# A change to a kernel

A Trainium2 kernel in Tile. Each change is traced through the code before it is run; then its result is given, and at the end why.

## The inputs

From the reference program:

~~~python
D_MODEL = 1024
BATCH = 1
SEQ = 128
DEPTH = 1
DEC_BATCH = 1
DEC_SEQ = 1024
PAST_LEN = 128
GRID_W = 64
MIX_WIDTH = D_MODEL
LRU_WIDTH = MIX_WIDTH // 2
LRU_BLOCKS = 8
LRU_BLOCK_W = LRU_WIDTH // LRU_BLOCKS
LRU_CONV_WIDTH = 4
LRU_CONV_PAD_LEFT = 2
LRU_C = 8.0
RET_WIDTH = MIX_WIDTH - LRU_WIDTH
RET_HEADS = 4
RET_HEAD_DIM = RET_WIDTH // RET_HEADS
RET_CHUNK = 128
IN_WIDTH = 2 * LRU_WIDTH + 4 * RET_WIDTH
FFN_HIDDEN = ((8 * D_MODEL // 3 + 127) // 128) * 128
FFN_CONV_WIDTH = 3
N_MOD = 6
EPS = 1e-6
kernel_name = 'hymba_rglru_retention_convffn_dit_step'
~~~

The reference program's inputs, by name, type and shape:

~~~text
x_prompt: float32 [1, 128, 1024]
x_sample: float32 [1, 1024, 1024]
state_lru_fw: float32 [1, 1, 512]
state_lru_bw: float32 [1, 1, 512]
state_ret_fw: float32 [1, 1, 4, 128, 128]
state_ret_bw: float32 [1, 1, 4, 128, 128]
c: float32 [1, 1024]
c_ctx: float32 [1024]
norm1_w: float32 [1, 1024]
w_mod: float32 [1, 1024, 6144]
b_mod: float32 [1, 6144]
w_in: float32 [1, 1024, 3072]
lru_conv_w: float32 [1, 4, 512]
lru_conv_b: float32 [1, 512]
lru_wa_fw: float32 [1, 8, 64, 64]
lru_ba_fw: float32 [1, 512]
lru_wx_fw: float32 [1, 8, 64, 64]
lru_bx_fw: float32 [1, 512]
lru_lambda_fw: float32 [1, 512]
lru_wa_bw: float32 [1, 8, 64, 64]
lru_ba_bw: float32 [1, 512]
lru_wx_bw: float32 [1, 8, 64, 64]
lru_bx_bw: float32 [1, 512]
lru_lambda_bw: float32 [1, 512]
ret_decay_fw: float32 [1, 4]
ret_decay_bw: float32 [1, 4]
ret_gn_w: float32 [1, 512]
w_out: float32 [1, 1024, 1024]
norm2_w: float32 [1, 1024]
ffn_w_gate: float32 [1, 1024, 2816]
ffn_w_up: float32 [1, 1024, 2816]
ffn_conv_w: float32 [1, 3, 3, 2816]
ffn_conv_b: float32 [1, 2816]
ffn_w_down: float32 [1, 2816, 1024]
final_norm_w: float32 [1024]
~~~

## The kernel

This version passes the check below. Parts that the changes do not touch are left out, as marked.

~~~python
import numpy as np
import concourse.bass as bass
import concourse.tile as tile
from concourse import mybir
F32 = mybir.dt.float32
F32R = mybir.dt.float32r
BF16 = mybir.dt.bfloat16
AF = mybir.ActivationFunctionType
ALU = mybir.AluOpType
MUL, ADD, SUB = ALU.mult, ALU.add, ALU.subtract
D = 1024
T = 1152
NB = 3
BW = 384
NT = 9
KD = 8
LW = 512
FH = 2816
NF = 22
EPS = 1e-6
U = T
HW = U + 16
P_N1, P_N2, P_CW, P_CB, P_GB, P_LAM, P_H0, P_GN = 0, 8, 16, 32, 36, 52, 385, 68
P_BM, P_FW, P_FB, P_NE, P_DL, P_C, P_BG = 72, 104, 302, 324, 352, 353, 369
NP = 393
SEQ = ('c1 m0 p0 x0 h0 m1 x1 h1 m2 x2 w1 c0 m3 x3 m4 x4 w2 m5 x5 l0 m6 x6 w3 p1 m7 x7 | '
       'y0 s0 t1 y1 s1 t2 l1 y2 s2 t3 y3 s3 t4 y4 s4 t5 y5 s5 t6 y6 s6 t7 y7 s7 t8 t0')
WARM, NU, CD = 4, 14, 1
PIN0 = True
PIN1 = False
PINH = True
PINS = False
G0 = 0
ND = (0, 6)
CPIN = ()
M0 = 9
FB = (6, 0, 1)
EXTRA = ((4, 'l', 0), (20, 'g', 0))
PA, PB = (), ()
PINL = True
PRE = (10, 300, 100)
PM = [(m, k) for m in (1, 2, 3) for k in range(0, 8, 2)]
TORD = (1, 2, 3, 0, 4, 5, 6, 7, 8)
ORDER = ("R0 L0 R0 L0 R0 L0 R0 R0 R1 L1 L0 R1 R0 L1 L1 R1 R1 R1 R1 L2 "
         "R2 L1 R2 L2 R2 R3 L2 R2 R2 R2 R3 L3 R3 R3 L3 R3 L3 R3 L2 L3")
FIRST = (0, 12, 16, 8)
class Rot:
    def __init__(self, views):
        self.v, self.i = views, -1
    def __call__(self):
        self.i += 1
        return self.v[self.i % len(self.v)]
def body(tc, I, O):
    nc = tc.nc
    V, S, G, PE, Q = nc.vector, nc.scalar, nc.gpsimd, nc.tensor, nc.sync
    from contextlib import ExitStack
    ctx = ExitStack()
    with ctx:
        cp_ = ctx.enter_context(tc.tile_pool(name="cst", bufs=1))
        wp = ctx.enter_context(tc.tile_pool(name="wp", bufs=1))
        hp = ctx.enter_context(tc.tile_pool(name="hp", bufs=16))
        pp = ctx.enter_context(tc.tile_pool(name="pp", bufs=1, space=bass.MemoryType.PSUM))
        dp = ctx.enter_context(tc.tile_pool(name="dp", bufs=1, space=bass.MemoryType.DRAM))
        ps = pp.tile([128, 8, 512], F32, name="ps")
        ysc = dp.tile([NT, KD, 128, 128], F32, name="ysc")
        x2sc = dp.tile([NT, 128, D], F32, name="x2sc")
        rvec = dp.tile([2, 4, 128], F32, name="rvec")
        tvec = dp.tile([4, 256], F32, name="tvec")
        mrow = dp.tile([2, 2, D], F32, name="mrow")
        def new(n):
            uid[0] += 1
            return cp_.tile([128, n], F32, name="c%d" % uid[0])
        uid = [0]
        ident, par = new(128), new(NP)
        Ac2, Bc2 = new(16), new(16)
        stat, mh = new(32), new(8)
        nlru, b1c, gcol = new(8), new(16), new(16)
        def wr():
            return wp.tile([128, 1024], F32, name="wr", tag="wr", bufs=4)
        def wh():
            return wp.tile([128, 1024], F32R, name="wh", tag="wh", bufs=3)
        def wl():
            return wp.tile([128, 1024], F32R, name="wl", tag="wl", bufs=3)
        def wg():
            return wp.tile([128, 1024], F32, name="wg", tag="g", bufs=2)
        def wt():
            return wp.tile([128, 1024], F32, name="wt", tag="wt", bufs=2)
        def ht_(n=U, dt=F32R, name="h", h0=0):
            return hp.tile([128, HW], dt, name=name, tag="h")[:, h0:h0 + n]
        pj = tc.tile_pool(name="pj", bufs=1)
        pq = pj.__enter__()
        def u_(name, n=U, dt=F32):
            return pq.tile([128, n], dt, name=name, tag="u", bufs=NU)
        def t_(name, n, bufs):
            return pq.tile([128, n], F32, name=name, tag=name, bufs=bufs)
        Ac1, Bc1, rcol, ecol, negsp, halfsp, mc = (
            t_(n, w, 1) for n, w in (("Ac1", 16), ("Bc1", 16), ("rcol", 28), ("ecol", 28), ("negsp", 8), ("halfsp", 8), ("mc", 64)))
        def pc(o, n=1):
            return par[:, o:o + n]
        hh = [ht_(U + 2, name="hh", h0=HW - U - 2) for _ in range(KD)]
        hl = [ht_(U + 2, name="hl", h0=HW - U - 2) for _ in range(KD)]
        def b3(v):
            return v.rearrange("p (b n) -> p b n", b=NB)
        def psg(b0):
            return ps[:, b0:b0 + NB, 0:BW]
        gb = Rot([0, 3])
        sbk = Rot([6, 7])
        def mm(out, l, r, start, stop):
            PE.matmul(out, l, r, start=start, stop=stop, skip_group_check=True)
        after, last_load = None, [None]
        def prep(src, n=1024, new=None):
            with tc.high_priority(offset=PREP):
                raw, h, l = (a()[:, :n] for a in new or (wr, wh, wl))
                with tc.issue_after(after) if after else ExitStack():
                    last_load[0] = Q.dma_start(raw, src)
                S.activation(h, raw, AF.Copy)
                G.tensor_tensor(l, raw, h.bitcast(F32), SUB)
            return h, l
        def cols(b, shift):
            return slice(b * BW, (b + 1) * BW) if not shift else slice(0 if b == 0 else 2 + b * BW, 2 + (b + 1) * BW)
        def gemm_T(b0, w, xh, xl, shift=False):
            h, l = (a.rearrange("p (k m) -> p k m", m=128) for a in w)
            nk = len(xh)
            for k in range(nk):
                for i, (a, x) in enumerate(((h, xh), (h, xl), (l, xh))):
                    for b in range(NB):
                        o = slice(2 if shift and b else 0, BW + 2 if shift else BW)
                        mm(ps[:, b0 + b, o], a[:, k, :], x[k][:, cols(b, shift)],
                           k == 0 and i == 0, k == nk - 1 and i == 2)
        def mj():
            return pq.tile([128, D], BF16, name="mj")
        def order():
            return tc.issue_after(after) if after else ExitStack()
        def crow_load(c):
            with order():
                ld = Q.dma_start(crow[c], I["crow"][:, c * D:(c + 1) * D].to_broadcast([128, D]))
            S.activation(crow[c], crow[c], AF.Silu)
            return ld
        xs, xb, msc, msh = {}, {}, {}, {}
        def x_load(k):
            xs[k] = u_("xs")[:, BW:]
            with order():
                return Q.dma_start(xs[k], I["xt"][k, :, BW:])
        def y_load(k):
            xb[k] = t_(*YT[k])
            with order():
                return Q.dma_start(xb[k], I["xt"][k, :, :BW])
        def mod_load(k):
            msc[k] = wg() if k % 2 else wr()
            with order():
                return Q.dma_start(msc[k], I["wm"][0, k])
        def shift_load(k):
            msh[k] = wr()
            with order():
                return Q.dma_start(msh[k], I["wms"][k])
        def tok_load(t):
            raw = wg()
            with order():
                ld = Q.dma_start(raw, I["x"][t * 128:(t + 1) * 128])
            S.activation(raw, raw, AF.Square, accum_out=stat[:, t:t + 1])
            return ld
        def par_load(i):
            with order():
                return Q.dma_start(ident, I["ident"]) if i else Q.dma_start(par, I["par"])
        YT = [(n, BW, c) for n, c in (("kb", 2), ("qf", 1), ("qb", 1), ("am", 1), ("kb", 2), ("qf", 1), ("qb", 1), ("am", 1))]
        crow = [wt() for c in range(2)]
# ... lines 167 to 170 left out
        for _ in range(WARM):
# ... lines 172 to 175 left out
        PREP = 0
        wf, wf0, wx = [], [], []
        def wf_load(p, v=slice(0, D)):
            if v.start == 0:
                wf0.append(u_("wraw")[:, :D])
            with order():
                return Q.dma_start(wf0[p][:, v], I["wfirst"][p, :, v])
        def half_load(i):
            return wf_load(0, slice(i * 512, (i + 1) * 512))
        def wf_prep(k):
            p, v = k // 2, slice(k % 2 * 512, (k % 2 + 1) * 512)
            if k % 2 == 0:
                wf.append((wh(), wl()) if p < 3 else (u_("wf", D, F32R), u_("wf", D, F32R)))
            h, l = (a[:, v] for a in wf[p])
            S.activation(h, wf0[p][:, v], AF.Copy)
            tc.keep_in_program_order(V.tensor_tensor(l, wf0[p][:, v], h.bitcast(F32), SUB))
        def wl_load(i):
            raw = wr()
            wx.append(raw)
            with order():
                return Q.dma_start(raw, I["win"][EXTRA[i][0]])
        def wx_prep(i):
            h, l = u_("wf", D, F32R), u_("wf", D, F32R)
            wf.append((h, l))
            S.activation(h, wx[i], AF.Copy)
            tc.keep_in_program_order(V.tensor_tensor(l, wx[i], h.bitcast(F32), SUB))
        def loads(seq):
            nonlocal after
            for a in seq.split():
                ld = {"w": wf_load, "m": mod_load, "s": shift_load, "x": x_load, "y": y_load, "c": crow_load,
                      "p": par_load, "l": wl_load, "h": half_load, "t": tok_load}[a[0]](int(a[1])) or last_load[0]
                after = ld.ins
# ... lines 208 to 233 left out
        def cond(v, k):
            return v.rearrange("p (c k) -> p c k", c=2)[:, :, k]
        def mod_dot(dst, k, raw, rows, junk, pin=False, cs=(1, 0), pool=()):
            for c in cs:
                if c in pool:
                    G.tensor_tensor(raw, raw, rows[c], MUL)
                    S.activation(raw, raw, AF.Copy, accum_out=dst[:, 8 * c + k:8 * c + k + 1])
                    continue
                i = V.scalar_tensor_tensor(junk if c == 1 else raw, raw, 1.0, rows[c], MUL, MUL,
                                           accum_out=dst[:, 8 * c + k:8 * c + k + 1])
                if pin and c == cs[0]:
                    tc.keep_in_program_order(i)
# ... lines 246 to 249 left out
        SS = u_("ss")
        def scale(k, c, pin=False):
            mod_dot(Ac1, k, msc[k], crow, mj(), pin, cs=(c,), pool=(0,) if k in PA else ())
            a = Ac1[:, 8 * c + k:8 * c + k + 1]
            S.activation(a, a, AF.Identity, bias=nb[:, k:k + 1], scale=pc(P_N1 + k))
        def shift(k):
            mod_dot(Bc1, k, msh[k], crow, mj(), pool=(0,) if k in PB else ())
            sh, bm = cond(Bc1, k), pc(P_BM + 8 + k)
            S.activation(hh[k][:, 0:2], sh, AF.Identity, bias=bm)
            V.scalar_tensor_tensor(hl[k][:, 0:2], sh, bm, hh[k][:, 0:2].bitcast(F32), ADD, SUB)
        def modulate(k, c, src, lo, hi, pin=False):
            sc = Ac1[:, 8 * c + k:8 * c + k + 1]
            h = hh[k][:, 2 + lo:2 + hi]
            S.activation(h, src, AF.Copy, scale=sc)
            i = V.scalar_tensor_tensor(hl[k][:, 2 + lo:2 + hi], src, sc, h.bitcast(F32), MUL, SUB)
            if pin:
                tc.keep_in_program_order(i)
        def norm(blks, b):
# ... lines 268 to 277 left out
            S.activation(r.rearrange("p (b n) -> p b n", b=n), ps[:, b:b + n, 0:BW], AF.Copy)
        def m_const(i, kind, c, src):
            d = mc[:, 2 * i:2 * i + 2]
            S.activation(d, src, AF.Copy, scale=128.0 ** -0.5 if kind == "k" else 1.0)
            if kind != "x":
                return [d]
            e = mc[:, 48 + 2 * c:50 + 2 * c]
            V.tensor_scalar(e, d, pc(P_CW + 8 + c), pc(P_CB + c), MUL, ADD)
            return [e, d]
        def m_func(kind, c):
            f = {"l": AF.Gelu_apprx_tanh, "g": AF.Silu}.get(kind, AF.Identity)
            sc = 128.0 ** -0.5 if kind == "k" else 1.0
            return ((f, pc(P_CW + 8 + c)), (f, 1.0)) if kind == "x" else ((f, sc),)
        def m_finish(kind, c, dst, cs, pin=False):
            for e, (d, (f, sc)) in enumerate(zip(dst, m_func(kind, c))):
                for n, v in enumerate((slice(0, 128), slice(128, T))):
                    i = S.activation(d[:, v], dst[-1][:, v], f, bias=cs[e][:, n:n + 1], scale=sc)
                    if pin:
                        tc.keep_in_program_order(i)
        def w_first(j, k):
            if j >= 4:
                return [v[:, k * 128:(k + 1) * 128] for v in wf[j]]
            return [v.rearrange("p (k j m) -> p k j m", k=2, j=4)[:, k % 2, j] for v in wf[k // 2]]
        def part(k, js, blks, bank, by_tile):
            prod = [(j, i, w, x) for j in js for i, (w, x) in enumerate(zip((0, 0, 1), (hh, hl, hh)))]
            prod = [p + (blk,) for p in (prod if by_tile else sorted(prod, key=lambda q: q[1])) for blk in blks]
            for j, i, w, x, blk in sorted(prod, key=lambda q: (q[1], q[4])) if k == 0 and len(blks) == 2 else prod:
                mm(ps[:, bank(j, blk), 2 if blk else 0:BW + 2], w_first(j, k)[w], x[k][:, cols(blk, True)],
                   k == 0 and i == 0, k == KD - 1 and i == 2)
        def sample(k):
            for lo, hi in ((BW, 2 * BW), (2 * BW, T)) if k == 0 else ((BW, T),):
                modulate(k, 1, xs[k][:, lo - BW:hi - BW], lo, hi, PINH)
        def block0(k):
            modulate(k, 0, xb[k][:, 0:128], 0, 128)
            modulate(k, 1, xb[k][:, 128:], 128, BW)
            shift(k)
# ... lines 314 to 331 left out
        FK = tuple(zip(FIRST, "xkvq", (0,) * 4)) + EXTRA
        def raw_out(i, b):
            S.activation(early[i][-1][:, BW:].rearrange("p (b n) -> p b n", b=2), ps[:, b:b + 2, 2:BW + 2], AF.Copy)
# ... lines 335 to 367 left out
        for _ in range(G0):
# ... lines 369 to 381 left out
        def mtile(i, kind, c):
# ... lines 383 to 393 left out
            return dst
        def mod_bg(m, k, dst, rows, junk, raw, pin=False):
            with tc.issue_after(after) if after and m < 4 else ExitStack():
                Q.dma_start(raw, I["wm"][m, k])
            mod_dot(dst, k, raw, rows, junk, pin, pool=(0,) if (m, k) in PM else ())
        def mod_gate(g, grow):
            for c in range(2):
                v = gcol[:, 8 * c:8 * c + 8]
                V.tensor_tensor(v, v, pc(P_BG + 8 * g, 8), ADD)
            b = sbk()
            PE.transpose(ps[0:16, b, 0:128], gcol, ident)
            S.activation(grow[0:16, 0:128], ps[0:16, b, 0:128], AF.Copy)
            Q.dma_start(mrow[g].rearrange("c (k n) -> (c k) n", n=128), grow[0:16, 0:128])
# ... lines 407 to 417 left out
        def lru(c):
# ... lines 419 to 429 left out
            gw = [a.rearrange("p (g m) -> p g m", m=128) for a in wgt]
            def gate(i, dst):
                g = gb()
                gemm_T(g, (gw[0][:, i, :], gw[1][:, i, :]), [xh], [xl])
                S.activation(b3(dst), psg(g), AF.Sigmoid, bias=pc(P_GB + 4 * i + c))
# ... lines 435 to 470 left out
        def ret(h):
            RK, = mtile(12 + h, "k", h)
            yield
            RV, = mtile(16 + h, "v", h)
            yield
            RVN, RSB, RSF = (u_(n) for n in ("rvn", "rsb", "rsf"))
# ... lines 477 to 485 left out
            SB, SF = (v[:, 0:1024].rearrange("p (c e) -> p c e", e=128) for v in (RSB, RSF))
# ... lines 487 to 526 left out
            RQ, = mtile(8 + h, "q", h)
            yield
            RG, = mtile(20 + h, "g", h)
            yield
            for blk in range(3):
# ... lines 532 to 542 left out
                for i in range(3):
                    t = 3 * blk + i
                    c = t - 1
                    o = ps[:, bo, i * 128:(i + 1) * 128]
                    mm(o, tl(am, i), tl(RVN, t), True, c < 0)
                    if c >= 0:
                        mm(o, tl(qb, i), SB[:, c], False, False)
                        mm(o, tl(qf, i), SF[:, c], False, True)
                on = t_("kb", BW, 2)
                bnst, bnag, gsc = t_("bnst", 18, 2), t_("bnag", 6, 2), t_("gsc", 8, 2)
# ... lines 553 to 557 left out
                var, rstd = gsc[:, 0:3], gsc[:, 3:6]
                V.tensor_scalar(var, ag[:, :, 1], EPS, None, ADD)
                G.tensor_tensor(rstd, var, mh[:, 0:3], ALU.pow)
                for i in range(3):
                    V.tensor_scalar(tl(on, i), ps[:, bo, i * 128:(i + 1) * 128], bnag[:, 2 * i:2 * i + 1],
                                    rstd[:, i:i + 1], SUB, MUL)
                b = sbk()
                for i in range(3):
                    PE.transpose(ps[:, b, i * 128:(i + 1) * 128], tl(on, i), ident)
                sl = slice(blk * BW, (blk + 1) * BW)
                V.scalar_tensor_tensor(RG[:, sl], ps[:, b, 0:BW], pc(P_GN + h), RG[:, sl], MUL, MUL)
                Q.dma_start(ysc[3 * blk:3 * blk + 3, 2 * h + 1].rearrange("t p i -> p t i"),
                            RG[:, sl].rearrange("p (t i) -> p t i", i=128))
            yield
        gens = {"LR"[i] + str(c): f(c) for c in range(4) for i, f in enumerate((lru, ret))}
        for i, g in enumerate(ORDER.split()):
            PREP = PRE[1] if i >= PRE[0] else PRE[2]
            next(gens[g])
            if i >= M0:
                mod_step()
        assert not todo
        Q.dma_start(O["nlru"], nlru)
        mod_gate(0, t_("so", 128, 1))
        g1 = [wg(), wg()]
        pj.__exit__(None, None, None)
        fp = ctx.enter_context(tc.tile_pool(name="fp", bufs=1))
        h2 = [fp.tile([128, KD, U], F32R, name="h2%d" % i) for i in range(2)]
        h2h, h2l = ([v[:, k, :] for k in range(KD)] for v in h2)
        woh = [ht_(D, name="woh") for _ in range(KD)]
        wol = [ht_(D, name="wol") for _ in range(KD)]
        Y = {}
        def y_load(t, part):
            if part == 0:
                Y[t] = (wh(), wl())
            y, (h, l) = wr(), Y[t]
            sl = slice(0, 768) if part == 0 else slice(768, 1024)
            ks = slice(0, 6) if part == 0 else slice(6, 8)
            Q.dma_start(y[:, sl].rearrange("p (k i) -> p k i", i=128), ysc[t, ks].rearrange("k p i -> p k i"))
            S.activation(h[:, sl], y[:, sl], AF.Copy)
            V.tensor_tensor(l[:, sl], y[:, sl], h[:, sl].bitcast(F32), SUB)
        def wo_prep(k):
            raw = wr()
            Q.dma_start(raw, I["wout"][k])
            S.activation(woh[k], raw, AF.Copy)
            G.tensor_tensor(wol[k], raw, woh[k].bitcast(F32), SUB)
        def nat(pair, xh, xl, w_h, w_l, first, last, hs=(0, 1)):
            for h in hs:
                for i, (a, w) in enumerate(((xh, w_h), (xh, w_l), (xl, w_h))):
                    mm(ps[:, pair + h, :], a, w[:, h * 512:(h + 1) * 512], first and i == 0, last and i == 2)
        def y_mm(t, k, pair):
            h, l = Y[t]
            sl = slice(k * 128, (k + 1) * 128)
            nat(pair, h[:, sl], l[:, sl], woh[k], wol[k], k == 0, k == KD - 1)
        def post(t, pair):
            xv = wr()
            Q.dma_start(xv, I["x"][t * 128:(t + 1) * 128])
            tm = wt()
            c = 0 if t == 0 else 1
            V.tensor_tensor(tm.rearrange("p (h n) -> p h n", h=2), ps[:, pair:pair + 2, :],
                            g1[c].rearrange("p (h n) -> p h n", h=2), MUL)
            V.tensor_tensor(xv, xv, tm, ADD)
            Q.dma_start(x2sc[t], xv)
            ss, rs = stat[:, t:t + 1], stat[:, 16 + t:17 + t]
            S.activation(tm, xv, AF.Square, accum_out=ss)
            V.tensor_scalar(ss, ss, 1.0 / D, EPS, MUL, ADD)
            G.tensor_tensor(rs, ss, mh[:, 0:1], ALU.pow)
            V.tensor_scalar(tm, xv, rs, None, MUL)
            ht = fp.tile([128, KD, 128], F32, name="ht", tag="ht")
            for q in range(2):
                b = sbk()
                for i in range(4):
                    k = 4 * q + i
                    PE.transpose(ps[:, b, i * 128:(i + 1) * 128], tm[:, k * 128:(k + 1) * 128], ident)
                for i in range(4):
                    k = 4 * q + i
                    S.activation(ht[:, k], ps[:, b, i * 128:(i + 1) * 128], AF.Identity,
                                 bias=Bc2[:, 8 * c + k:8 * c + k + 1], scale=Ac2[:, 8 * c + k:8 * c + k + 1])
            w = [v[:, :, t * 128:(t + 1) * 128] for v in h2]
            V.tensor_copy(w[0], ht)
            V.tensor_tensor(w[1], ht, w[0].bitcast(F32), SUB)
        pr = Rot([0, 2, 4])
        for c in range(2):
            Q.dma_start(g1[c], mrow[0, c:c + 1].to_broadcast([128, D]))
        pairs = {}
        for t in range(3):
            pairs[t] = pr()
            y_load(t, 0)
        for k in range(6):
            wo_prep(k)
            for t in range(3):
                y_mm(t, k, pairs[t])
        wo_prep(6)
        wo_prep(7)
        for t in range(3):
            y_load(t, 1)
            for k in (6, 7):
                y_mm(t, k, pairs[t])
            post(t, pairs[t])
        y_load(3, 0)
        for t in range(3, NT):
            p_ = pr()
            if t + 1 < NT:
                y_load(t + 1, 0)
            y_load(t, 1)
            for k in range(KD):
                y_mm(t, k, p_)
            post(t, p_)
        acc = [ht_(D, F32, "acc") for t in range(NT)]
        A = [(ht_(name="ah"), ht_(name="al")) for _ in range(2)]
        gr, cvs = ht_(dt=F32, name="gr"), [ht_(dt=F32, name="cva") for _ in range(2)]
        rs3 = lambda v: v[:, 128:].rearrange("p (r c) -> p r c", c=64)
        def ffn_gate(n):
            cva = cvs[n % 2]
            w = prep(I["wffn"][n, 0])
            g = 0
            gemm_T(g, w, h2h, h2l)
            S.activation(b3(cva), psg(g), AF.Identity, bias=pc(P_FB + n), scale=pc(P_FW + 9 * n + 4))
            S.activation(b3(gr), psg(g), AF.Copy)
            gs, cs = rs3(gr), rs3(cva)
            for j in range(9):
                dr, dc = j // 3 - 1, j % 3 - 1
                if dr == 0 and dc == 0:
                    continue
                wt = pc(P_FW + 9 * n + j)
                rl, rh, cl, ch = max(0, -dr), 16 - max(0, dr), max(0, -dc), 64 - max(0, dc)
                o = cs[:, rl:rh, cl:ch]
                i = V.scalar_tensor_tensor(o, gs[:, rl + dr:rh + dr, cl + dc:ch + dc], wt, o, MUL, ADD)
                if n in CPIN and j == 0:
                    tc.keep_in_program_order(i)
                if dr == 0:
                    o = cva[:, max(0, -dc):128 - max(0, dc)]
                    V.scalar_tensor_tensor(o, gr[:, max(0, dc):128 - max(0, -dc)], wt, o, MUL, ADD)
            S.activation(cva, cva, AF.Gelu_apprx_tanh)
        def ffn_up(n):
            cva = cvs[n % 2]
            w = prep(I["wffn"][n, 1])
            g = 3
            gemm_T(g, w, h2h, h2l)
            with tc.high_priority(offset=150):
                V.tensor_tensor(b3(cva), b3(cva), psg(g), MUL)
            ah, al = A[n % 2] if n < NF - 1 else (h2h[0], h2l[0])
            S.activation(ah, cva, AF.Copy)
            V.tensor_tensor(al, cva, ah.bitcast(F32), SUB)
            return ah, al
        pf = Rot([6, 3, 0, 6, 3, 6, 0, 6, 0])
        AA = {}
        def down_mm(t, pair, n, w, first, last, hs=(0, 1)):
            ah, al = AA[n]
            sl = slice(t * 128, (t + 1) * 128)
            nat(pair, ah[:, sl], al[:, sl], w[0], w[1], first, last, hs)
        def hv(v):
            return v.rearrange("p (h n) -> p h n", h=2)
        def ffn_down(n):
            w = prep(I["wdown"][n])
            for t in range(NT):
                pair = pf()
                down_mm(t, pair, n, w, True, True)
                if n == 0:
                    V.tensor_copy(hv(acc[t]), ps[:, pair:pair + 2, :])
                else:
                    with tc.high_priority(offset=150):
                        V.tensor_tensor(hv(acc[t]), hv(acc[t]), ps[:, pair:pair + 2, :], ADD)
        ffn_gate(0)
        AA[0] = ffn_up(0)
        ffn_gate(1)
        ffn_down(0)
        ffn_gate(2)
        AA[1] = ffn_up(1)
        for n in range(2, NF):
            if n + 1 < NF:
                ffn_gate(n + 1)
            if n < NF - 2:
                ffn_down(n - 1)
            AA[n] = ffn_up(n)
            if n == 2:
                crow = [wt() for c in range(2)]
                for c in range(2):
                    crow_load(c)
            if 3 <= n < 11:
                mod_bg(4, n - 3, gcol, crow, fp.tile([128, D], BF16, name="mj2", tag="ht"), wr())
            if n == 11:
                mod_gate(1, wt())
                g2 = [wg(), wg()]
                for c in range(2):
                    Q.dma_start(g2[c], mrow[1, c:c + 1].to_broadcast([128, D]))
        fnw = wt()
        Q.dma_start(fnw, I["fnw"].to_broadcast([128, D]))
        def last_prep(n, h, l, fold):
            raw = wr()
            Q.dma_start(raw, I["wdown"][n])
            if fold:
                V.tensor_tensor(raw, raw, g2[1], MUL)
            S.activation(h, raw, AF.Copy)
            (G if fold else V).tensor_tensor(l, raw, h.bitcast(F32), SUB)
            return h, l
        def x2_add(t):
            x2 = wr()
            Q.dma_start(x2, x2sc[t])
            V.tensor_tensor(acc[t], acc[t], g2[0 if t == 0 else 1], MUL)
            V.tensor_tensor(acc[t], acc[t], x2, ADD)
        def out_tile(t, w, more=None):
            pair = pf()
            halves = 1 if t < NT - 1 else 2
            ss, rs = stat[:, t:t + 1], stat[:, 16 + t:17 + t]
            part = stat[:, 30:32]
            for h in range(halves):
                for i in range(3):
                    down_mm(t, pair, NF - 3 + i, w[i], i == 0, i == 2, (0, 1) if halves == 1 else (h,))
                sl = slice(0, D) if halves == 1 else slice(h * 512, (h + 1) * 512)
                p = ps[:, pair:pair + 2, :] if halves == 1 else ps[:, pair + h:pair + h + 1, :]
                v = lambda a: a[:, sl].rearrange("p (h n) -> p h n", n=512)
                with tc.high_priority(offset=150):
                    if t == 0:
                        tm = wr()
                        V.tensor_tensor(v(tm), p, v(g2[0]), MUL)
                        V.tensor_tensor(acc[t], acc[t], tm, ADD)
                    else:
                        V.tensor_tensor(v(acc[t]), v(acc[t]), p, ADD)
                S.activation(cvs[0][:, sl], acc[t][:, sl], AF.Square, scale=1.0 / 32,
                             accum_out=ss if halves == 1 else part[:, h:h + 1])
                if halves > 1 and h == 0:
                    G.tensor_tensor(cvs[1][:, sl], acc[t][:, sl], fnw[:, sl], MUL)
            if halves > 1:
                with tc.high_priority(offset=150):
                    V.scalar_tensor_tensor(ss, part[:, 0:1], EPS, part[:, 1:2], ADD, ADD)
                    G.tensor_tensor(rs, ss, mh[:, 0:1], ALU.pow)
            else:
                V.tensor_scalar(ss, ss, EPS, None, ADD)
                G.tensor_tensor(rs, ss, mh[:, 0:1], ALU.pow)
            dst = O["yp"] if t == 0 else O["ys"][(t - 1) * 128:t * 128]
            if halves > 1:
                S.activation(acc[t][:, 0:512], cvs[1][:, 0:512], AF.Copy, scale=rs)
            def finish(h, n, pin=False):
                sl = slice(h * n, (h + 1) * n)
                if halves == 1 or h:
                    i = V.scalar_tensor_tensor(acc[t][:, sl], acc[t][:, sl], rs, fnw[:, sl], MUL, MUL)
                    if pin:
                        tc.keep_in_program_order(i)
                Q.dma_start(dst[:, sl], acc[t][:, sl])
            if t == TORD[-2]:
                finish(0, 512)
                return lambda: finish(1, 512, True)
            if more:
                more()
            for h in range(halves):
                finish(h, D // halves)
        last = [last_prep(n, wh(), wl(), True) for n in range(NF - 3, NF)]
        tiles = TORD
        for t in tiles[:4]:
            x2_add(t)
        last0 = [last_prep(NF - 3 + i, h2h[1 + i][:, :D], h2l[1 + i][:, :D], False) for i in range(3)]
        for t in tiles[4:]:
            x2_add(t)
        more = None
        for t in tiles:
            more = out_tile(t, last if t else last0, more)
_OUTS = {"yp": (128, D), "ys": (1024, D), "nlru": (128, 8), "nret_fw": (4, 128, 128), "nret_bw": (4, 128, 128)}
def _pack(inputs):
    f = {k: np.asarray(v, dtype=np.asarray(v).dtype) for k, v in inputs.items()}
    col = lambda a, n: np.asarray(a).reshape(n, 128).T
    d = {}
    d["x"] = np.concatenate([f["x_prompt"][0], f["x_sample"][0]], 0)
    d["xt"] = d["x"].T.reshape(8, 128, T)
    par = np.zeros((128, NP), np.float32)
    def put(o, a):
        par[:, o:o + a.shape[1]] = a
    put(P_N1, col(f["norm1_w"][0], 8))
    put(P_N2, col(f["norm2_w"][0], 8))
    put(P_CW, col(f["lru_conv_w"][0], 16))
    put(P_CB, col(f["lru_conv_b"][0], 4))
    for i, n in enumerate(("lru_ba_fw", "lru_bx_fw", "lru_ba_bw", "lru_bx_bw")):
        put(P_GB + 4 * i, col(f[n][0], 4))
    for i, s in enumerate(("fw", "bw")):
        put(P_LAM + 4 * i, col(f["lru_lambda_" + s][0], 4))
        put(P_H0 + 4 * i, col(f["state_lru_" + s][0, 0], 4))
    put(P_LAM + 8, np.repeat(np.concatenate([f["ret_decay_fw"], f["ret_decay_bw"]], 1), 128, axis=0))
    put(P_GN, col(f["ret_gn_w"][0], 4))
    bm = f["b_mod"][0].reshape(6, D)
    for i, m in enumerate((1, 0, 3, 4)):
        put(P_BM + 8 * i, col(bm[m], 8))
    put(P_FW, f["ffn_conv_w"][0].reshape(9, NF, 128).transpose(2, 1, 0).reshape(128, 9 * NF))
    put(P_FB, col(f["ffn_conv_b"][0], NF))
    p = np.arange(128, dtype=np.float32)
    ne = np.stack([p + 1, 127 - p, 0 * p + 128, p + 1, 128 - p, p, 0 * p + 128], 1)
    put(P_NE, np.repeat(ne, 4, axis=1))
    par[127, P_DL] = 1.0
    for i, m in enumerate((2, 5)):
        put(P_BG + 8 * i, col(bm[m], 8))
    put(P_C, np.stack([col(f["c_ctx"], 8), col(f["c"][0], 8)], 2).reshape(128, 16))
    d["par"] = par
    d["ident"] = np.eye(128, dtype=np.float32)
    wm = f["w_mod"][0].reshape(D, 6, 8, 128).transpose(1, 2, 3, 0)
    d["wm"] = wm[[1, 3, 4, 2, 5]]
    d["wms"] = wm[0]
    d["crow"] = np.concatenate([f["c_ctx"], f["c"][0]]).reshape(1, 2 * D)
    d["win"] = f["w_in"][0].reshape(8, 128, 24, 128).transpose(2, 1, 0, 3).reshape(24, 128, 1024)
    d["wfirst"] = d["win"][list(FIRST)].reshape(4, 128, 4, 2, 128).transpose(2, 1, 3, 0, 4).reshape(4, 128, 1024)
    wg = np.zeros((4, 128, 4, 128), np.float32)
    for i, n in enumerate(("lru_wa_fw", "lru_wx_fw", "lru_wa_bw", "lru_wx_bw")):
        for b in range(8):
            s = 64 * (b % 2)
            wg[b // 2, s:s + 64, i, s:s + 64] = f[n][0, b]
    d["wgate"] = wg.reshape(4, 128, 512)
    d["sret"] = np.stack([f["state_ret_fw"][0, 0], f["state_ret_bw"][0, 0]])
    d["wout"] = f["w_out"][0].reshape(2, 4, 128, D).transpose(1, 0, 2, 3).reshape(8, 128, D)
    g, u = (f[n][0].reshape(8, 128, NF, 128).transpose(2, 1, 0, 3).reshape(NF, 128, 1024)
            for n in ("ffn_w_gate", "ffn_w_up"))
    d["wffn"] = np.stack([g, u], 1)
    d["wdown"] = f["ffn_w_down"][0].reshape(NF, 128, D)
    d["fnw"] = f["final_norm_w"].reshape(1, D)
    return {k: np.ascontiguousarray(v) for k, v in d.items()}
def kernel(**inputs):
# ... lines 870 to 873 left out
    I = {n: nc.dram_tensor("in_" + n, a.shape, mybir.dt.from_np(a.dtype), kind="ExternalInput").ap()
         for n, a in arrays.items()}
    O = {n: nc.dram_tensor("out_" + n, s, F32, kind="ExternalOutput").ap() for n, s in _OUTS.items()}
# ... lines 877 to 884 left out
~~~

## The check

Each version is built for the chip and then run in the instruction-level simulator with its race detector on. The run must end, and the outputs must be finite and agree with the reference within bounds. A version can fail by a data race, a semaphore race, a deadlock, NaN or inf, wrong values, a read of memory that it has not written, or a refusal by the build. The simulator fills memory that was never written with NaN and refuses most reads of bytes that still belong to an earlier tile. Tile gives a tile its slot at its first write; tiles of one tag take their slots in the order in which the code first writes them, while other ready work may be reordered; a deadlock over slots is found when the kernel is built.

## Change 1, to the kernel above

~~~diff
--- before.py
+++ after.py
@@ -20,6 +20,7 @@
 EPS = 1e-6
 U = T
 HW = U + 16
+FW, EV, FD = 200, 150, 100
 P_N1, P_N2, P_CW, P_CB, P_GB, P_LAM, P_H0, P_GN = 0, 8, 16, 32, 36, 52, 385, 68
 P_BM, P_FW, P_FB, P_NE, P_DL, P_C, P_BG = 72, 104, 302, 324, 352, 353, 369
 NP = 393
@@ -67,6 +68,8 @@
         rvec = dp.tile([2, 4, 128], F32, name="rvec")
         tvec = dp.tile([4, 256], F32, name="tvec")
         mrow = dp.tile([2, 2, D], F32, name="mrow")
+        hsc = dp.tile([6, 128, D], F32, name="hsc")
+        asc = dp.tile([NF, 128, T], F32, name="asc")
         def new(n):
             uid[0] += 1
             return cp_.tile([128, n], F32, name="c%d" % uid[0])
@@ -580,9 +583,10 @@
         mod_gate(0, t_("so", 128, 1))
         g1 = [wg(), wg()]
         pj.__exit__(None, None, None)
-        fp = ctx.enter_context(tc.tile_pool(name="fp", bufs=1))
-        h2 = [fp.tile([128, KD, U], F32R, name="h2%d" % i) for i in range(2)]
-        h2h, h2l = ([v[:, k, :] for k in range(KD)] for v in h2)
+        fpc = tc.tile_pool(name="fp", bufs=1)
+        fp = fpc.__enter__()
+        xb0 = [fp.tile([128, KD, BW], F32R, name="xb%d" % i) for i in range(2)]
+        xq = {q: [fp.tile([128, 4, BW], F32R, name="x%s%d" % (q, i)) for i in range(2)] for q in ("11", "21", "22")}
         woh = [ht_(D, name="woh") for _ in range(KD)]
         wol = [ht_(D, name="wol") for _ in range(KD)]
         Y = {}
@@ -632,9 +636,13 @@
                     k = 4 * q + i
                     S.activation(ht[:, k], ps[:, b, i * 128:(i + 1) * 128], AF.Identity,
                                  bias=Bc2[:, 8 * c + k:8 * c + k + 1], scale=Ac2[:, 8 * c + k:8 * c + k + 1])
-            w = [v[:, :, t * 128:(t + 1) * 128] for v in h2]
-            V.tensor_copy(w[0], ht)
-            V.tensor_tensor(w[1], ht, w[0].bitcast(F32), SUB)
+            sl = slice(t % 3 * 128, (t % 3 + 1) * 128)
+            parts = {0: ((xb0, ht),), 1: ((xq["11"], ht[:, 0:4]), (xq["21"], ht[:, 4:8])), 2: ((xq["22"], ht[:, 4:8]),)}
+            for (xh, xl), src in parts[t // 3]:
+                V.tensor_copy(xh[:, :, sl], src)
+                V.tensor_tensor(xl[:, :, sl], src, xh[:, :, sl].bitcast(F32), SUB)
+            if t >= 3:
+                Q.dma_start(hsc[t - 3].rearrange("p (k i) -> p k i", i=128), ht)
         pr = Rot([0, 2, 4])
         for c in range(2):
             Q.dma_start(g1[c], mrow[0, c:c + 1].to_broadcast([128, D]))
@@ -653,164 +661,230 @@
             for k in (6, 7):
                 y_mm(t, k, pairs[t])
             post(t, pairs[t])
-        y_load(3, 0)
-        for t in range(3, NT):
+        WO = (3, 6, 4, 7, 5, 8)
+        y_load(WO[0], 0)
+        for j, t in enumerate(WO):
             p_ = pr()
-            if t + 1 < NT:
-                y_load(t + 1, 0)
+            if j + 1 < len(WO):
+                y_load(WO[j + 1], 0)
             y_load(t, 1)
             for k in range(KD):
                 y_mm(t, k, p_)
             post(t, p_)
-        acc = [ht_(D, F32, "acc") for t in range(NT)]
-        A = [(ht_(name="ah"), ht_(name="al")) for _ in range(2)]
-        gr, cvs = ht_(dt=F32, name="gr"), [ht_(dt=F32, name="cva") for _ in range(2)]
+        t123 = [[ht_(name="t") for _ in range(2)] for _ in range(4)]
+        t4 = [ht_(name="t") for _ in range(3)]
+        gr = [ht_(dt=F32, name="gr") for _ in range(4)]
+        ga = [ht_(dt=F32, name="ga"), fp.tile([128, U], F32, name="ga")]
+        bw = lambda v, j: v[:, j * BW:(j + 1) * BW]
+        def xt(T, hl):
+            return [bw(t123[k][hl], T - 1) if T < 4 else bw(t4[(4 * hl + k) // 3], (4 * hl + k) % 3) for k in range(4)]
+        X = {q: [[v[:, k] for k in range(4)] for v in xq[q]] for q in xq}
+        X.update({"t%d" % T: [xt(T, hl) for hl in range(2)] for T in range(1, 5)})
+        X0 = [[v[:, k] for k in range(KD)] for v in xb0]
+        def t_build(i):
+            a, b = wg(), wg()
+            Q.dma_start(a, hsc[i])
+            Q.dma_start(b, hsc[3 + i])
+            a, b = (v.rearrange("p (k i) -> p k i", i=128) for v in (a, b))
+            tt = [wt().rearrange("p (k q i) -> p k q i", q=4, i=128) for _ in range(2)]
+            for j, t in enumerate(tt):
+                f, g = slice(2 * j, 2 * j + 2), slice(4 + 2 * j, 6 + 2 * j)
+                V.tensor_tensor(t[:, :, 0], b[:, f], a[:, f], SUB)
+                V.tensor_tensor(t[:, :, 1], b[:, g], t[:, :, 0], SUB)
+                V.tensor_tensor(t[:, :, 2], b[:, g], b[:, f], SUB)
+                V.tensor_tensor(t[:, :, 3], a[:, g], t[:, :, 1], SUB)
+            sl = slice(i * 128, (i + 1) * 128)
+            for k in range(4):
+                src = tt[k // 2][:, k % 2]
+                h, l = (v.rearrange("p (q n) -> p q n", n=BW)[:, :, sl] for v in t123[k])
+                S.activation(h, src[:, 0:3], AF.Copy)
+                V.tensor_tensor(l, src[:, 0:3], h.bitcast(F32), SUB)
+                h, l = X["t4"][0][k][:, sl], X["t4"][1][k][:, sl]
+                S.activation(h, src[:, 3], AF.Copy)
+                V.tensor_tensor(l, src[:, 3], h.bitcast(F32), SUB)
+        psf = ps.rearrange("p b n -> p (b n)")
+        cvp = psf[:, 0:U]
+        reg = Rot([psf[:, U:U + BW]] + [ps[:, b, 0:BW] for b in range(3, 8)])
         rs3 = lambda v: v[:, 128:].rearrange("p (r c) -> p r c", c=64)
-        def ffn_gate(n):
-            cva = cvs[n % 2]
-            w = prep(I["wffn"][n, 0])
-            g = 0
-            gemm_T(g, w, h2h, h2l)
-            S.activation(b3(cva), psg(g), AF.Identity, bias=pc(P_FB + n), scale=pc(P_FW + 9 * n + 4))
-            S.activation(b3(gr), psg(g), AF.Copy)
-            gs, cs = rs3(gr), rs3(cva)
+        def ffn_w(src1, src2):
+            hi = tc.high_priority(offset=FW)
+            hi.__enter__()
+            raw = [wr(), wr()]
+            for r, s_ in zip(raw, (src1, src2)):
+                Q.dma_start(r, s_)
+            a11, a12, a21, a22 = (r[:, j * 512:(j + 1) * 512] for r in raw for j in range(2))
+            s12, s34 = wr(), wr()
+            G.tensor_tensor(s12[:, :512], a21, a22, ADD)
+            G.tensor_tensor(s12[:, 512:], s12[:, :512], a11, SUB)
+            G.tensor_tensor(s34[:, :512], a11, a21, SUB)
+            G.tensor_tensor(s34[:, 512:], a12, s12[:, 512:], SUB)
+            out = []
+            for n, r in enumerate((raw[0], s12, s34, raw[1])):
+                if n % 3 == 0:
+                    h, l = wh(), wl()
+                else:
+                    h = wp.tile([128, 1024], F32R, name="sh", tag="g", bufs=2)
+                    l = wp.tile([128, 1024], F32R, name="sl", tag="wt", bufs=2)
+                S.activation(h, r, AF.Copy)
+                G.tensor_tensor(l, r, h.bitcast(F32), SUB)
+                out.append([v.rearrange("p (k m) -> p k m", m=128) for v in (h, l)])
+            hi.__exit__(None, None, None)
+            n1, s12, s34, n2 = out
+            f = lambda w, j: [v[:, 4 * j:4 * j + 4] for v in w]
+            return dict(n1=n1, n2=n2, a11=f(n1, 0), a12=f(n1, 1), a22=f(n2, 1), s1=f(s12, 0), s2=f(s12, 1),
+                        s3=f(s34, 0), s4=f(s34, 1))
+        def prod(o, w, x, first):
+            nk = len(x[0])
+            for k in range(nk):
+                for i, (a, b) in enumerate(((0, 0), (0, 1), (1, 0))):
+                    mm(o, w[a][:, k, :], x[b][k], first and k == 0 and i == 0, k == nk - 1 and i == 2)
+        def tmp(name):
+            return fp.tile([128, BW], F32, name=name, tag=name)
+        class Pair:
+            def __init__(self, w, d):
+                self.w, self.d = w, d
+            def b0(self, j):
+                o = reg()
+                prod(o, self.w["n%d" % (j + 1)], X0, True)
+                S.activation(bw(self.d[j], 0), o, AF.Copy)
+            def p1(self):
+                self.A = reg()
+                prod(self.A, self.w["a11"], X["11"], True)
+                self.p = tmp("p1")
+                S.activation(self.p, self.A, AF.Copy)
+            def p2(self):
+                prod(self.A, self.w["a12"], X["21"], False)
+                S.activation(bw(self.d[0], 1), self.A, AF.Copy)
+            def p6(self):
+                self.B = reg()
+                prod(self.B, self.w["s2"], X["t2"], True)
+                self.u = tmp("u6")
+                with tc.high_priority(offset=EV):
+                    V.tensor_tensor(self.u, self.p, self.B, ADD)
+            def p5(self):
+                self.C = reg()
+                prod(self.C, self.w["s1"], X["t1"], True)
+                self.v = tmp("u5")
+                with tc.high_priority(offset=EV):
+                    V.tensor_tensor(self.v, self.p, self.C, ADD)
+            def p7(self):
+                prod(self.B, self.w["s3"], X["t3"], False)
+                with tc.high_priority(offset=EV):
+                    V.tensor_tensor(bw(self.d[1], 2), self.v, self.B, ADD)
+            def p4(self):
+                prod(self.B, self.w["a22"], X["t4"], False)
+                with tc.high_priority(offset=EV):
+                    V.tensor_tensor(bw(self.d[1], 1), self.p, self.B, ADD)
+            def p3(self):
+                prod(self.C, self.w["s4"], X["22"], False)
+                with tc.high_priority(offset=EV):
+                    V.tensor_tensor(bw(self.d[0], 2), self.u, self.C, ADD)
+            def run(self, steps):
+                for s_ in steps.split():
+                    if s_ in "01":
+                        self.b0(int(s_))
+                    else:
+                        getattr(self, s_)()
+        STEPS = "p1 p6 p5 0 p7 p2 1 p4 p3"
+        def conv(n, g):
+            S.activation(cvp, g, AF.Identity, bias=pc(P_FB + n), scale=pc(P_FW + 9 * n + 4))
+            gs, cs = rs3(g), rs3(cvp)
             for j in range(9):
                 dr, dc = j // 3 - 1, j % 3 - 1
                 if dr == 0 and dc == 0:
                     continue
-                wt = pc(P_FW + 9 * n + j)
+                wt_ = pc(P_FW + 9 * n + j)
                 rl, rh, cl, ch = max(0, -dr), 16 - max(0, dr), max(0, -dc), 64 - max(0, dc)
                 o = cs[:, rl:rh, cl:ch]
-                i = V.scalar_tensor_tensor(o, gs[:, rl + dr:rh + dr, cl + dc:ch + dc], wt, o, MUL, ADD)
-                if n in CPIN and j == 0:
-                    tc.keep_in_program_order(i)
+                V.scalar_tensor_tensor(o, gs[:, rl + dr:rh + dr, cl + dc:ch + dc], wt_, o, MUL, ADD)
                 if dr == 0:
-                    o = cva[:, max(0, -dc):128 - max(0, dc)]
-                    V.scalar_tensor_tensor(o, gr[:, max(0, dc):128 - max(0, -dc)], wt, o, MUL, ADD)
-            S.activation(cva, cva, AF.Gelu_apprx_tanh)
-        def ffn_up(n):
-            cva = cvs[n % 2]
-            w = prep(I["wffn"][n, 1])
-            g = 3
-            gemm_T(g, w, h2h, h2l)
-            with tc.high_priority(offset=150):
-                V.tensor_tensor(b3(cva), b3(cva), psg(g), MUL)
-            ah, al = A[n % 2] if n < NF - 1 else (h2h[0], h2l[0])
-            S.activation(ah, cva, AF.Copy)
-            V.tensor_tensor(al, cva, ah.bitcast(F32), SUB)
-            return ah, al
-        pf = Rot([6, 3, 0, 6, 3, 6, 0, 6, 0])
-        AA = {}
-        def down_mm(t, pair, n, w, first, last, hs=(0, 1)):
-            ah, al = AA[n]
-            sl = slice(t * 128, (t + 1) * 128)
-            nat(pair, ah[:, sl], al[:, sl], w[0], w[1], first, last, hs)
-        def hv(v):
-            return v.rearrange("p (h n) -> p h n", h=2)
-        def ffn_down(n):
-            w = prep(I["wdown"][n])
-            for t in range(NT):
-                pair = pf()
-                down_mm(t, pair, n, w, True, True)
-                if n == 0:
-                    V.tensor_copy(hv(acc[t]), ps[:, pair:pair + 2, :])
-                else:
-                    with tc.high_priority(offset=150):
-                        V.tensor_tensor(hv(acc[t]), hv(acc[t]), ps[:, pair:pair + 2, :], ADD)
-        ffn_gate(0)
-        AA[0] = ffn_up(0)
-        ffn_gate(1)
-        ffn_down(0)
-        ffn_gate(2)
-        AA[1] = ffn_up(1)
-        for n in range(2, NF):
-            if n + 1 < NF:
-                ffn_gate(n + 1)
-            if n < NF - 2:
-                ffn_down(n - 1)
-            AA[n] = ffn_up(n)
-            if n == 2:
-                crow = [wt() for c in range(2)]
-                for c in range(2):
-                    crow_load(c)
-            if 3 <= n < 11:
-                mod_bg(4, n - 3, gcol, crow, fp.tile([128, D], BF16, name="mj2", tag="ht"), wr())
-            if n == 11:
-                mod_gate(1, wt())
-                g2 = [wg(), wg()]
-                for c in range(2):
-                    Q.dma_start(g2[c], mrow[1, c:c + 1].to_broadcast([128, D]))
-        fnw = wt()
-        Q.dma_start(fnw, I["fnw"].to_broadcast([128, D]))
-        def last_prep(n, h, l, fold):
-            raw = wr()
-            Q.dma_start(raw, I["wdown"][n])
-            if fold:
-                V.tensor_tensor(raw, raw, g2[1], MUL)
-            S.activation(h, raw, AF.Copy)
-            (G if fold else V).tensor_tensor(l, raw, h.bitcast(F32), SUB)
+                    o = cvp[:, max(0, -dc):128 - max(0, dc)]
+                    V.scalar_tensor_tensor(o, g[:, max(0, dc):128 - max(0, -dc)], wt_, o, MUL, ADD)
+            S.activation(ga[n % 2], cvp, AF.Gelu_apprx_tanh)
+        def gated(n, u):
+            V.tensor_tensor(ga[n % 2], ga[n % 2], u, MUL)
+            Q.dma_start(asc[n], ga[n % 2])
+        def ffn_pair(p, m):
+            return Pair(ffn_w(I["wffn"][2 * p, m], I["wffn"][2 * p + 1, m]), gr[2 * m:2 * m + 2])
+        g0 = ffn_pair(0, 0)
+        g0.run("0 1")
+        for i in range(3):
+            t_build(i)
+        g0.run("p1 p2" if False else "p1 p6 p5 p7 p2 p4 p3")
+        for p in range(NF // 2):
+            if p:
+                g0 = ffn_pair(p, 0)
+                g0.run(STEPS)
+            for j in range(2):
+                conv(2 * p + j, gr[j])
+            u0 = ffn_pair(p, 1)
+            u0.run(STEPS)
+            for j in range(2):
+                gated(2 * p + j, gr[2 + j])
+        fpc.__exit__(None, None, None)
+        p2 = ctx.enter_context(tc.tile_pool(name="p2", bufs=1))
+        n_ = lambda name, bufs=1, dt=F32: p2.tile([128, D], dt, name=name, tag=name, bufs=bufs)
+        hv = lambda v: v.rearrange("p (h n) -> p h n", n=512)
+        def a_prep(n, g):
+            a = ht_(dt=F32R, name="a")
+            raw, h, l = (bw(a, j) for j in range(3))
+            with tc.high_priority(offset=FD):
+                Q.dma_start(raw.bitcast(F32), asc[n][:, g * BW:(g + 1) * BW])
+                S.activation(h, raw.bitcast(F32), AF.Copy)
+                V.tensor_tensor(l, raw.bitcast(F32), h.bitcast(F32), SUB)
             return h, l
-        def x2_add(t):
-            x2 = wr()
-            Q.dma_start(x2, x2sc[t])
-            V.tensor_tensor(acc[t], acc[t], g2[0 if t == 0 else 1], MUL)
-            V.tensor_tensor(acc[t], acc[t], x2, ADD)
-        def out_tile(t, w, more=None):
-            pair = pf()
-            halves = 1 if t < NT - 1 else 2
+        crow = g2 = fnw = None
+        PREP = FD
+        def out_tile(t, pair):
+            halves = 2 if t == NT - 1 else 1
             ss, rs = stat[:, t:t + 1], stat[:, 16 + t:17 + t]
             part = stat[:, 30:32]
+            xv = n_("xv", 3)
+            Q.dma_start(xv, x2sc[t])
+            dst = O["yp"] if t == 0 else O["ys"][(t - 1) * 128:t * 128]
+            tm, sq = n_("tm", 3), n_("sq")
+            w = D // halves
             for h in range(halves):
-                for i in range(3):
-                    down_mm(t, pair, NF - 3 + i, w[i], i == 0, i == 2, (0, 1) if halves == 1 else (h,))
-                sl = slice(0, D) if halves == 1 else slice(h * 512, (h + 1) * 512)
-                p = ps[:, pair:pair + 2, :] if halves == 1 else ps[:, pair + h:pair + h + 1, :]
-                v = lambda a: a[:, sl].rearrange("p (h n) -> p h n", n=512)
-                with tc.high_priority(offset=150):
-                    if t == 0:
-                        tm = wr()
-                        V.tensor_tensor(v(tm), p, v(g2[0]), MUL)
-                        V.tensor_tensor(acc[t], acc[t], tm, ADD)
-                    else:
-                        V.tensor_tensor(v(acc[t]), v(acc[t]), p, ADD)
-                S.activation(cvs[0][:, sl], acc[t][:, sl], AF.Square, scale=1.0 / 32,
+                sl = slice(h * w, (h + 1) * w)
+                with tc.high_priority(offset=EV):
+                    V.tensor_tensor(hv(tm[:, sl]), ps[:, pair + h * (halves - 1):pair + h + 3 - halves, :],
+                                    hv(g2[0 if t == 0 else 1][:, sl]), MUL)
+                    V.tensor_tensor(tm[:, sl], tm[:, sl], xv[:, sl], ADD)
+                S.activation(sq[:, sl], tm[:, sl], AF.Square, scale=1.0 / 32,
                              accum_out=ss if halves == 1 else part[:, h:h + 1])
-                if halves > 1 and h == 0:
-                    G.tensor_tensor(cvs[1][:, sl], acc[t][:, sl], fnw[:, sl], MUL)
             if halves > 1:
-                with tc.high_priority(offset=150):
-                    V.scalar_tensor_tensor(ss, part[:, 0:1], EPS, part[:, 1:2], ADD, ADD)
-                    G.tensor_tensor(rs, ss, mh[:, 0:1], ALU.pow)
+                V.scalar_tensor_tensor(ss, part[:, 0:1], EPS, part[:, 1:2], ADD, ADD)
             else:
                 V.tensor_scalar(ss, ss, EPS, None, ADD)
-                G.tensor_tensor(rs, ss, mh[:, 0:1], ALU.pow)
-            dst = O["yp"] if t == 0 else O["ys"][(t - 1) * 128:t * 128]
-            if halves > 1:
-                S.activation(acc[t][:, 0:512], cvs[1][:, 0:512], AF.Copy, scale=rs)
-            def finish(h, n, pin=False):
-                sl = slice(h * n, (h + 1) * n)
-                if halves == 1 or h:
-                    i = V.scalar_tensor_tensor(acc[t][:, sl], acc[t][:, sl], rs, fnw[:, sl], MUL, MUL)
-                    if pin:
-                        tc.keep_in_program_order(i)
-                Q.dma_start(dst[:, sl], acc[t][:, sl])
-            if t == TORD[-2]:
-                finish(0, 512)
-                return lambda: finish(1, 512, True)
-            if more:
-                more()
+            G.tensor_tensor(rs, ss, mh[:, 0:1], ALU.pow)
             for h in range(halves):
-                finish(h, D // halves)
-        last = [last_prep(n, wh(), wl(), True) for n in range(NF - 3, NF)]
-        tiles = TORD
-        for t in tiles[:4]:
-            x2_add(t)
-        last0 = [last_prep(NF - 3 + i, h2h[1 + i][:, :D], h2l[1 + i][:, :D], False) for i in range(3)]
-        for t in tiles[4:]:
-            x2_add(t)
-        more = None
-        for t in tiles:
-            more = out_tile(t, last if t else last0, more)
+                sl = slice(h * w, (h + 1) * w)
+                V.scalar_tensor_tensor(tm[:, sl], tm[:, sl], rs, fnw[:, sl], MUL, MUL)
+                Q.dma_start(dst[:, sl], tm[:, sl])
+        pd = Rot([0, 2, 4, 6])
+        for g in range(3):
+            pairs = [pd() for _ in range(3)]
+            for n in range(NF):
+                w = prep(I["wdown"][n])
+                ah, al = a_prep(n, g)
+                for i in range(3):
+                    sl = slice(i * 128, (i + 1) * 128)
+                    nat(pairs[i], ah[:, sl], al[:, sl], w[0], w[1], n == 0, n == NF - 1)
+                if g == 0 and n == 3:
+                    crow = [n_("crow", 2) for c in range(2)]
+                    for c in range(2):
+                        crow_load(c)
+                if g == 0 and 4 <= n < 12:
+                    mod_bg(4, n - 4, gcol, crow, n_("mj2", 1, BF16), n_("mw", 2))
+                if g == 0 and n == 12:
+                    mod_gate(1, n_("sq"))
+                    g2 = [n_("g2", 2), n_("g2", 2)]
+                    for c in range(2):
+                        Q.dma_start(g2[c], mrow[1, c:c + 1].to_broadcast([128, D]))
+                    fnw = n_("fnw")
+                    Q.dma_start(fnw, I["fnw"].to_broadcast([128, D]))
+            for i in range(3):
+                out_tile(3 * g + i, pairs[i])
 _OUTS = {"yp": (128, D), "ys": (1024, D), "nlru": (128, 8), "nret_fw": (4, 128, 128), "nret_bw": (4, 128, 128)}
 def _pack(inputs):
     f = {k: np.asarray(v, dtype=np.asarray(v).dtype) for k, v in inputs.items()}
~~~

### Trace

1. The hunks in order.
   - Constants: adds `FW, EV, FD = 200, 150, 100`.
   - DRAM tiles: `hsc` [6,128,1024] and `asc` [22,128,1152].
   - Pool `fp`: opened by hand; `h2` is replaced by `xb0` (two [128,8,384]) and `xq` (six [128,4,384]).
   - `post`: splits `ht` into `xb0`/`xq` and stores tiles 3 to 8 into `hsc`.
   - Output projection: tile order becomes `WO = (3, 6, 4, 7, 5, 8)`.
   - FFN: new `t123`, `t4`, `gr`, `ga` in tag `h`, `t_build` in tags `g` and `wt`, `ffn_w` in tags `wr`, `wh`, `wl`, `g`, `wt`, class `Pair`, and PSUM regions `cvp` and `reg`.
   - Tail: `fp` is closed, pool `p2` is opened, and the down projection accumulates over all 22 n in PSUM with `a_prep` tiles in tag `h`.

2. `hsc` indices. `post` stores `hsc[t - 3]` for t = 3..8, so indices 0..5. `t_build(i)` reads `hsc[i]` and `hsc[3 + i]` for i = 0..2, tiles 3+i and 6+i. All six are written before the first `t_build`. The DRAM tile is tracked like the others, so its loads follow the stores.

3. `post` slices. For t = 3, `t % 3` is 0 and `parts[1]` writes `xq["11"]` from k 0–3 and `xq["21"]` from k 4–7. For t = 8, `parts[2]` writes only `xq["22"]` from k 4–7, columns 256–383. The quadrant k 0–3 of block 2 is not stored as an operand. Does a product need it? `X` is read as 11, 21, 22, t1..t4 only; it enters T1 and T3 through `b[:, f]` from `hsc`. Nothing unwritten is read.

4. Algebra of the seven products. `s12` holds S1 = a21+a22 and S2 = S1−a11; `s34` holds S3 = a11−a21 and S4 = a12−S2. `t_build` gives T1 = B12−B11, T2 = B22−T1, T3 = B22−B12, T4 = B21−T2. `p4` writes P1+P6+P7+P4. Expanded, this is C21, since T4 has the sign that makes the term an addition. `p7` writes (P1+P5)+(P6+P7) = C22, `p3` writes (P1+P6)+(P5+P3) = C12, and `p2` writes P1+P2 = C11. The values agree.

5. PSUM accumulation in `reg`. `prod(self.B, self.w["s3"], X["t3"], False)` continues after P6 has been read. The PSUM page states that `last_mm` leaves the bits set and that a matmul without `first_mm` adds where they are set, so here, where `mm` passes `skip_group_check=True`, continuing after a stop works if no other `first_mm` touches that bank. Six regions sit in banks 2, 3, 4, 5, 6, 7, one per bank, and a pair takes five (A, B, C and two `b0`), so a live group is not cleared.
   Bank 2 also holds `cvp` columns 1024–1151, written by ScalarE and VectorE. Those writes do not change the bits, and Tile serializes two engines on a bank.

6. Operand legality. In `conv`, `gs` comes from `gr` in SBUF and only `o` is in PSUM, so there is one PSUM tensor input. `self.p` and `self.v` are SBUF. GpSimd touches only `wr`, `sh`, `sl`, and small SBUF tiles. No PSUM operand reaches it.

7. Slots of tag `h`, `bufs=16`. `woh` and `wol` take 16. Afterwards `t123` takes 8, `t4` 3, `gr` 4 and `ga[0]` 1, giving 16. They get slots as the output projection finishes; no seventeenth is needed until `a_prep`, whose `asc` inputs are stored by then. `t4` holds 8 pieces of 384 in three tiles: index (4·hl+k)//3 runs 0..2. This closes.

8. Space. Old `fp`: 2·8·1152·4 = 73728 plus `ht` 4096 = 77824 bytes. New: 24576 + 36864 + 4096 + 4608 (`ga`) + 3·1536 = 74752, smaller. `p2`, opened after `fp` closes, holds 14 tiles of 4096 and one of 2048, smaller again. No space refusal follows.

9. Slots of tags `g` and `wt`, two each. The history for `g`: `g1 = [wg(), wg()]` holds both until the last `post`. Then `g0 = ffn_pair(0, 0)` calls `ffn_w`, whose loop at n = 1 and 2 executes
   `h = wp.tile([128, 1024], F32R, name="sh", tag="g", bufs=2)` and `l = wp.tile([128, 1024], F32R, name="sl", tag="wt", bufs=2)`.
   `S.activation(h, r, AF.Copy)` is the first write of each `sh`, and the GpSimd subtraction that of each `sl`. After `g1` is released, both `g` slots belong to the high parts of `s12` and `s34`; once `post`'s `tm` tiles are gone, both `wt` slots belong to the low parts.

10. When are those released? The readers are `p5` (`s1`), `p6` (`s2`), `p7` (`s3`) and `p3` (`s4`). The call `g0.run("0 1")` uses only `n1` and `n2`, which are in `wh`/`wl`, so it releases none of the four.

11. Next comes `t_build(0)`: `a, b = wg(), wg()` followed by `Q.dma_start(a, hsc[i])`. This first write needs a slot of tag `g`. In code order it follows both `sh` writes, and tiles of one tag take slots in that order. So it waits for the release of `s12`'s high part, whose last reader is in `p5`/`p6`. The two `wt()` tiles of `t_build` likewise wait for `sl`.

12. Could `p6` or `p5` run first? `p6` does `prod(self.B, self.w["s2"], X["t2"], True)`, and `X["t2"]` is a slice of `t123`, whose only writers are in `t_build`: `S.activation(h, src[:, 0:3], AF.Copy)`, with `src` from `tt`, computed from `a` and `b`. `p5` needs T1 by the same path.
    The cycle: load of `a` → slot of `sh` → `p5`/`p6` finished → T1/T2 → load of `a`.
    Could the other `g` slot free it? That is `s34`'s high part, needed by `p7` (T3), which needs the same `t_build`. Could reordering help? The tag's order is fixed and `FW` priority only moves `ffn_w` earlier. The cycle holds on every schedule.

13. Later pairs. For p ≥ 1 no `t_build` stands between weights and products, so `g` and `wt` rotate normally. `wr` takes four per call, and each is freed by its split. The single `p1`, `u6`, `u5` buffers are freed by the previous pair's `p4`, `p3` and `p7`.

14. Tail. `pd` gives pairs 0, 2, 4 for g = 0, while `mod_gate` uses `sbk` banks 6 or 7. For g = 1 the pairs are 6, 0, 2, and for g = 2 they are 4, 6, 0. `crow`, `g2` and `fnw` are set at n = 3 and 12 of g = 0, before the first `out_tile`. Nothing fails here.

15. Weighing. Left-out lines (lru, ret, norm, mtile, mod_step, decays, kernel) do not bear on tags `g` and `wt` at this point. No printed line suggests an earlier refusal at tracing. The slot cycle of steps 9 to 12 is certain on every schedule, and slot deadlocks are found at build. The forecast is a deadlock.

Verdict before the run: it deadlocks (chance of passing: 3 in 100).

### Result

The version deadlocked.

~~~text
DeadlockException: Deadlock detected!
Tile wg_4667 (needed by I-4669, InstDMACopy from kernel.py::686) is waiting for a slot of tag 'g' of pool 'wp' (bufs=2); all of that tag's slots are held by sh_4605, sh_4609.
Tile p1_4913 (needed by I-4914, InstActivation from kernel.py::754) is waiting for a slot of tag 'p1' (without tag= or offset=, a tile's tag is its name) of pool 'fp' (bufs=1); all of that tag's slots are held by p1_4769.
Tile wh_5059 (needed by I-5061, InstActivation from kernel.py::728) is waiting for a slot of tag 'wh' (without tag= or offset=, a tile's tag is its name) of pool 'wp' (bufs=3); all of that tag's slots are held by wh_4613, wh_4885, wh_4897.
Tile wr_5053 (needed by I-5055, InstTensorTensor from kernel.py::717) is waiting for a slot of tag 'wr' (without tag= or offset=, a tile's tag is its name) of pool 'wp' (bufs=4); all of that tag's slots are held by wr_4879, wr_4880, wr_5049, wr_5050.
If the tiles on a line above must be live at the same time, raise bufs= for their tag or give some of them another tag.
  line 951, in kernel: with tile.TileContext(nc, schedule_with_timeline_sim=True) as tc:
~~~

## Trying a fix

Steps 9 to 12 found it: `wg_4667` is the `a` of `t_build(0)`, and `sh_4605` and `sh_4609` are the `sh` tiles of `ffn_pair(0, 0)`. The three `t_build` calls must precede that call; raising `bufs` would cost space and is not needed.

~~~diff
--- before.py
+++ after.py
@@ -807,8 +807,8 @@
         def ffn_pair(p, m):
             return Pair(ffn_w(I["wffn"][2 * p, m], I["wffn"][2 * p + 1, m]), gr[2 * m:2 * m + 2])
+        for i in range(3):
+            t_build(i)
         g0 = ffn_pair(0, 0)
         g0.run("0 1")
-        for i in range(3):
-            t_build(i)
         g0.run("p1 p2" if False else "p1 p6 p5 p7 p2 p4 p3")
         for p in range(NF // 2):
~~~

`t_build` now waits only for `g1`, the `tm` tiles and `woh`/`wol`, whose readers all precede it in the code; each `sh` and `sl` then waits for `t_build` tiles that can finish. Tag `h` still needs 16 slots and no space is added. The `p1`, `wh` and `wr` waits of the message should clear as consequences. The remaining risk is a numerical or PSUM fault in the never simulated products or the tail; it looks small. Chance of passing: 84 in 100.

The patched version passed the check.

The pass confirms the slot cycle and that the `p1`, `wh` and `wr` waits fell with it; the patched version was not run on a chip. The patch cures the fault and gives up only the early place of `ffn_pair(0, 0)`, that is, of its weight splits and its block 0 products. "must precede" is too strong: separate tags for the tiles of `t_build` would also break the cycle. "waits only for" is false: `Q.dma_start(a, hsc[i])` also waits for the `hsc` stores.

## Why change 1 failed

The rule that decides is the check's: tiles of one tag are first written in code order, so priority cannot put a load of `t_build` ahead of a first write that stands before it. Before the change no such order arose: in the printed FFN no product read a tile of tag `g` or `wt`, so none held a slot there.

On a chip. The build stops while the instructions are being ordered, so no program exists and nothing reaches a chip.

The trace in hindsight. Steps 9 to 12 decided it, and their cycle holds.

Step 6 is false in "GpSimd touches only `wr`, `sh`, `sl`, and small SBUF tiles": at n = 0 and 3 `ffn_w` also has it read `wh` and write `wl`, and `prep` does the same. All are SBUF, so its finding that no PSUM operand reaches GpSimd stands.

Step 9 is false in "holds both until the last `post`": `post` reads `g1[c]` with `c = 0 if t == 0 else 1`, so `g1[0]` is last read in the `post` of tile 0 and only `g1[1]` is held until the last `post`. The cycle does not depend on this. Step 1 puts all of `ga` in tag `h`, but `ga[1]` is a tile of pool `fp`, as steps 7 and 8 count it.

Step 11's `wt` wait is not shown in the message; those tiles are written from `a` and `b`, so they are blocked earlier, by the load of `a`. The trace named no second fault, and none showed. The pass of the patched version bears out, within the check, the findings of steps 4, 5, 7, 8, 13 and 14 on algebra, accumulation, `h` slots, space, later pairs and the tail.

To carry over. When a change reuses a small tag for new long-lived operands, list that tag's first writes in code order and check that no holder's last reader depends, through data or through waits for other slots, on a later tile of the same tag that needs the holder's slot.
